# A change to a kernel

A Trainium2 kernel in raw Bass. Each change is traced through the code before it is run; then its result is given, and at the end why.

## The inputs

From the reference program:

~~~python
D_MODEL = 1024
BATCH = 1
SEQ = 256
DEPTH = 2
HEAD_DIM = 64
N_HEADS_SB = 8
N_HEADS_RET = 8
N_HEADS_SWA = 16
N_KV_SWA = 4
WINDOW = 128
Q_BLOCK = 128
RET_CHUNK = 128
ROPE_THETA = 10000.0
N_GROUPS = 4
EXPERTS_PER_GROUP = 8
N_EXPERTS = N_GROUPS * EXPERTS_PER_GROUP
TOP_K_IN_GROUP = 2
D_EXPERT = 512
MOE_BLOCK = 256
EPS = 1e-6
W_SB = N_HEADS_SB * HEAD_DIM
W_RET = N_HEADS_RET * HEAD_DIM
IN_AB = 3 * W_SB + 4 * W_RET
OUT_AB = W_SB + W_RET
W_Q_SWA = N_HEADS_SWA * HEAD_DIM
W_KV_SWA = N_KV_SWA * HEAD_DIM
IN_C = W_Q_SWA + 2 * W_KV_SWA
N_EVEN = (DEPTH + 1) // 2
N_ODD = DEPTH // 2
kernel_name = 'hybrid_sb_retnet_swa_hmoe'
_drawn_inputs = setup_inputs
def setup_inputs(seed: int = 0) -> dict:
    key = jax.random.key(seed)
    ks = jax.random.split(key, 20)
    f32 = jnp.float32
    nrm = lambda k, shape, fan_in: jax.random.normal(k, shape, f32) * (fan_in ** -0.5)
    return {
        'x': jax.random.normal(ks[0], (BATCH, SEQ, D_MODEL), f32),
        'attn_norm_g': 1.0 + 0.02 * jax.random.normal(ks[1], (DEPTH, D_MODEL), f32),
        'ffn_norm_g': 1.0 + 0.02 * jax.random.normal(ks[2], (DEPTH, D_MODEL), f32),
        'w_in_ab': nrm(ks[3], (N_EVEN, D_MODEL, IN_AB), D_MODEL),
        'w_out_ab': nrm(ks[4], (N_EVEN, OUT_AB, D_MODEL), OUT_AB),
        'ret_gn_g': 1.0 + 0.02 * jax.random.normal(ks[5], (N_EVEN, W_RET), f32),
        'w_in_c': nrm(ks[6], (N_ODD, D_MODEL, IN_C), D_MODEL),
        'b_in_c': 0.02 * jax.random.normal(ks[7], (N_ODD, IN_C), f32),
        'sinks': 0.5 * jax.random.normal(ks[8], (N_ODD, N_HEADS_SWA), f32),
        'w_out_c': nrm(ks[9], (N_ODD, W_Q_SWA, D_MODEL), W_Q_SWA),
        'b_out_c': 0.02 * jax.random.normal(ks[10], (N_ODD, D_MODEL), f32),
        'w_group': nrm(ks[11], (DEPTH, D_MODEL, N_GROUPS), D_MODEL),
        'w_expert_router': nrm(ks[12], (DEPTH, D_MODEL, N_EXPERTS), D_MODEL),
        'w_gate': nrm(ks[13], (DEPTH, N_EXPERTS, D_MODEL, D_EXPERT), D_MODEL),
        'w_up': nrm(ks[14], (DEPTH, N_EXPERTS, D_MODEL, D_EXPERT), D_MODEL),
        'w_down': nrm(ks[15], (DEPTH, N_EXPERTS, D_EXPERT, D_MODEL), D_EXPERT),
        'final_norm_g': 1.0 + 0.02 * jax.random.normal(ks[16], (D_MODEL,), f32),
    }
def setup_inputs(seed=0):
    import zlib
    import numpy as np
    out = dict(_drawn_inputs(seed))
    spreads = {}
    factors = {'sinks': 4.896, 'final_norm_g': 2.864}
    for name, (base, spread) in spreads.items():
        noise = np.random.default_rng([zlib.crc32(name.encode()), seed]).standard_normal(out[name].shape)
        drawn = base * np.exp(spread * noise) if base else spread * noise
        out[name] = __import__('jax').numpy.asarray(drawn.astype(out[name].dtype))
    for name, factor in factors.items():
        out[name] = (out[name] * factor).astype(out[name].dtype)
    return out
~~~

## The kernel

This version passes the check below. Parts that the changes do not touch are left out, as marked.

~~~python
from contextlib import ExitStack
import numpy as np
import concourse.bass as bass
from concourse import mybir
F32 = mybir.dt.float32
I32 = mybir.dt.int32
ALU = mybir.AluOpType
ACT = mybir.ActivationFunctionType
AX_X = mybir.AxisListType.X
P = 128
D = 1024
S = 256
NB = S // P
KD = D // P
HD = 64
HALF = 512
DEPTH = 2
SB_HEADS = 8
SB_GROUPS = SB_HEADS // 2
RET_HEADS = 8
TRI = 384
AB_IN = 7
AB_UNITS = AB_IN + 2
SWA_HEADS = 16
KV_HEADS = 4
C_IN = 3
C_UNITS = C_IN + 2
EXPERTS = 32
GROUPS = 4
PER_GROUP = EXPERTS // GROUPS
DE = 512
MH = DE // P
CAP = 64
PASSES = S // CAP
PAIRS = EXPERTS // 2
ROUTER = GROUPS + EXPERTS
RING = 6
# ... lines 38 to 46 stand in the diff
    inv = f32(10000.0) ** (-np.arange(0, HD, 2, dtype=f32) / f32(HD))
    ang = np.arange(S, dtype=f32)[:, None] * inv[None, :]
# ... lines 49 to 69 stand in the diff
            return ctx.enter_context(nc.semaphore(name))
        ring = sb("ring", [P, RING, UNIT])
        h = sb("h", [P, NB, D])
# ... lines 73 to 87 stand in the diff
        gate_all = sb("gate_all", [P, NB, PASSES * EXPERTS])
        tmp = sb("tmp", [P, 800])
        rounds = sb("rounds", [1, DEPTH, 2], I32)
        arena = sb("arena", [P, 16800])
        pos = [0]
        def carve(*shape, at=None):
            n = int(np.prod(shape))
            lo = pos[0] if at is None else at
            if at is None:
                pos[0] += n
            assert lo + n <= 16800
            v = arena[:, lo:lo + n]
# ... lines 100 to 104 left out
        sb_qT, sb_kT, sb_v = carve(SB_GROUPS, S), carve(SB_GROUPS, S), carve(NB, HALF)
        sb_w = carve(4, TRI)
        r_q, r_k, r_v, r_gate = (carve(NB, HALF) for _ in range(4))
        rope_a, rope_b = carve(NB, HALF), carve(NB, HALF)
        r_w = carve(2, TRI)
        catT = carve(KD, S)
        decay = carve(RET_HEADS, S)
# ... lines 112 to 115 left out
        c_q, c_k, c_v = carve(NB, D), carve(NB, KV_HEADS * 2 * HD), carve(NB, KV_HEADS * HD)
        c_in, c_a, c_b = carve(NB, HALF), carve(NB, HALF), carve(NB, HALF)
        c_kT = carve(KV_HEADS, S)
        c_s, c_p, c_pT = carve(2, TRI), carve(2, TRI), carve(2, TRI)
        c_o = carve(NB, D)
        c_min, c_sum, c_den = (carve(SWA_HEADS, NB) for _ in range(3))
        c_bin, c_bout = carve(C_IN * HALF), carve(D)
        c_qT = hnT
        attT = carve(KD, S, at=0)
        pos[0] = 0
        pick, pick_w = carve(NB, P), carve(NB, P)
        xeT = carve(KD, P)
        e_silu, e_h, e_hT = carve(DE), carve(DE), carve(MH, P)
        e_y = carve(D)
        pick_wT = carve(S)
        final_gain = carve(D, at=15700)
        spent = [0]
        def small(*shape):
            n = int(np.prod(shape))
# ... lines 135 to 141 left out
        logits = small(NB, ROUTER)
        g_max, g_sum, g_prob, g_best = (small(NB) for _ in range(4))
        g_less, g_exp, g_score, g_hot = (small(NB, GROUPS) for _ in range(4))
        e_all = small(NB, GROUPS, PER_GROUP)
        e_log, e_less, e_score, e_hot1, e_rest, e_hot2 = (small(NB, PER_GROUP) for _ in range(6))
        e_max, e_best, e_max2, e_ratio, e_den, gate1, gate2 = (small(NB) for _ in range(7))
        e_gate1, e_gate2, e_gates, e_both = (small(NB, PER_GROUP) for _ in range(4))
        chosen, gates, rank = (small(NB, GROUPS, PER_GROUP) for _ in range(3))
        fullest, fullest_all = small(1), small(1)
# ... lines 151 to 170 stand in the diff
        rooted = sem("rooted")
        rms_done = sem("rms_done")
        turned = sem("turned")
        normed = sem("normed")
        h_done = sem("h_done")
        out_ready = sem("out_ready")
        out_done = sem("out_done")
        ab = {n: sem("ab_" + n) for n in (
            "used", "act_evac", "rope_mul", "roped", "z", "log1p", "softplus", "cum", "expw",
            "weights", "av", "cat", "rq_turned", "rk_turned", "rq", "rk", "inner", "decayed", "ret_o",
            "gn", "gn_var", "gn_root", "gn_turned", "gn_cat", "out")}
        ab_landed = [sem(f"ab_landed{i}") for i in range(RING)]
        cc = {n: sem("c_" + n) for n in (
            "used", "biased", "rope_swap", "roped", "k_turned", "k", "q_turned", "q", "scores", "masked",
            "prob", "sink", "sink_exp", "p_turned", "pT", "o", "o_norm", "o_turned", "att_act", "att_dve",
            "out", "bias_h")}
        c_landed = [sem(f"c_landed{i}") for i in range(C_UNITS)]
        moe = []
        for l in range(DEPTH):
            m = {n: sem(f"m{l}_{n}") for n in (
                "logits", "group_less", "group_exp", "second", "second_exp", "chosen", "ranked", "fullest",
                "fullest_row", "rounds", "gathered", "xe", "silu", "hidden", "h_turned", "hT",
                "pickT", "pickT_sb", "y_low", "y_high", "pick", "pick_w", "used", "combined")}
            m["landed"] = [sem(f"m{l}_landed{i}") for i in range(RING)]
            moe.append(m)
        x_v = x[0].rearrange("(b p) d -> p b d", p=P)
        out_v = out[0].rearrange("(b p) d -> p b d", p=P)
        w_ab_v = w_in_ab[0].rearrange("(p k) n -> p k n", k=KD)
        w_c_v = w_in_c[0].rearrange("(p k) n -> p k n", k=KD)
        wo_ab_v = w_out_ab[0].rearrange("(u c p) n -> u p c n", u=2, p=P)
        wo_c_v = w_out_c[0].rearrange("(u c p) n -> u p c n", u=2, p=P)
        C_COLS = [2 * HALF, 0, HALF]
        OUT_BANKS = [0, 1, 6, 7]
        def slot_in(s):
# ... lines 205 to 210 stand in the diff
            return bass.AP(v.tensor, v.offset, [[0, P], [1, n]])
        def per_head(v, heads):
            return v.rearrange("p (h a c) -> p h a c", h=heads, a=2)
        def swapped(v, heads):
            ps, pn = v.ap[0]
            return bass.AP(v.tensor, v.offset + HD // 2, [[ps, pn], [HD, heads], [-HD // 2, 2], [1, HD // 2]])
        def over_heads(v, heads):
            ps, pn = v.ap[0]
            return bass.AP(v.tensor, v.offset, [[ps, pn], [0, heads], [HD // 2, 2], [1, HD // 2]])
        def spread(v, n):
            return v.unsqueeze(len(v.shape)).broadcast_to([*v.shape, n])
# ... lines 222 to 227 left out
        def of_pair(t, i):
            return spread(t[:, :, bass.ds(2 * i, 2)], CAP)
        before2 = before.unsqueeze(1).broadcast_to([P, 2, P])
        def head_rows(t, head, chunk=None):
            off = (head % 2) * HD
            return t[off:off + HD, head // 2 if chunk is None else chunk, :]
        block = ctx.enter_context(nc.Block())
        @block.sync
        def _(sp):
            def expert_unit(l, e, kind):
                one = bass.ds(e, 1)
# ... lines 239 to 251 stand in the diff
                    for j in range(RING):
# ... lines 253 to 261 stand in the diff
                    sp.wait_ge(ab["used"], u - RING + 1)
                if u < AB_IN:
                    sp.dma_start(slot_in(s), w_ab_v[:, :, u * HALF:(u + 1) * HALF]).then_inc(ab_landed[s], 16)
# ... lines 265 to 281 stand in the diff
                sp.dma_start(out_v[:, b, :], hr[:, b].rearrange("p k c -> p (k c)")).then_inc(out_done, 16)
            sp.wait_ge(out_done, 16 * NB)
        @block.gpsimd
        def _(pool):
            steps = [0]
# ... lines 287 to 300 left out
            for v, dst in enumerate((r_q, r_k)):
                pool.wait_ge(ab["rope_mul"], v + 1)
                pool.tensor_tensor(flat(dst), flat(rope_a), flat(rope_b), ALU.add).then_inc(ab["roped"], 1)
            def experts(l):
                m = moe[l]
                def weighted(i):
                    pool.tensor_tensor(pair_rows(pick_w), pair_rows(pick), of_pair(gate_all, i),
                                       ALU.mult).then_inc(m["pick_w"], 1)
# ... lines 309 to 317 left out
            link(pool.tensor_scalar(flat(gn_rstd), flat(gn_sum), HD * EPS, None, ALU.add))
            pool.tensor_tensor(flat(gn_rstd), flat(gn_rstd), minus_half[:], ALU.pow).then_inc(ab["gn_root"], 1)
# ... lines 320 to 322 left out
            for u in range(C_IN):
                heads = SB_HEADS if u else KV_HEADS
                pool.wait_ge(cc["biased"], u + 1)
                if u:
                    pool.wait_ge(cc["roped"], u)
                for b in range(NB):
                    op = pool.tensor_tensor(per_head(c_b[:, b, 0:heads * HD], heads),
# ... lines 330 to 336 stand in the diff
            inverse_rms(3)
            experts(1)
            inverse_rms(4)
        @block.scalar
        def _(act):
            steps = [0]
            def link(op):
                steps[0] += 1
# ... lines 345 to 370 stand in the diff
                    op = act.activation(dst[j], bank[2 * (u % 2) + j][:], func, scale=scale)
                op.then_inc(ab["act_evac"], 1)
            def chunks(t):
                return [flat(t[:, 2 * j:2 * j + 2, :]) for j in range(2)]
            def blocks(t):
                return [t[:, b, :] for b in range(NB)]
            def log1p(g):
                act.wait_ge(ab["z"], g + 1)
                for s in range(2):
                    t = sb_w[:, 2 * (g % 2) + s, :]
                    link(act.activation(t, bank[4 + 2 * (g % 2) + s][:, 0:TRI], ACT.Abs))
                    link(act.activation(t, t, ACT.Exp, scale=-1.0))
                    act.activation(t, t, ACT.Ln, bias=1.0).then_inc(ab["log1p"], 1)
            def stick_weights(g):
                act.wait_ge(ab["cum"], g + 1)
                for s in range(2):
                    act.activation(sb_w[:, 2 * (g % 2) + s, :], bank[4 + 2 * (g % 2) + s][:, 0:TRI],
                                   ACT.Exp).then_inc(ab["expw"], 1)
            evac(0, chunks(sb_qT), ACT.Copy, HD ** -0.5)
# ... lines 390 to 402 left out
            for j in range(2):
                op = act.activation(flat(r_kT[:, 2 * j:2 * j + 2, :]), bank[4 + j][:], ACT.Copy)
            op.then_inc(ab["rk"], 1)
            def experts(l):
                m = moe[l]
# ... lines 408 to 411 left out
                def silu(i, first=False):
                    act.wait_ge(m["used"], 3 * i + 1)
# ... lines 414 to 416 left out
                def copy_hidden(i):
                    act.wait_ge(m["h_turned"], i + 1)
                    act.activation(flat(e_hT), bank[6][:], ACT.Copy).then_inc(m["hT"], 1)
                def copy_last(i):
                    act.wait_ge(m["used"], 3 * i)
                    act.activation(e_y[:, HALF:D], bank[5][:], ACT.Copy).then_inc(m["y_high"], 1)
                    act.wait_ge(m["pickT"], i)
                    act.activation(pick_wT, bank[7][:, 0:S], ACT.Copy).then_inc(m["pickT_sb"], 1)
# ... lines 425 to 427 left out
                n = act.value_load(rounds[0:1, l, 0:1], min_val=PAIRS, max_val=PAIRS * PASSES)
                with act.Fori(1, n) as i:
                    copy_last(i)
                    silu(i)
# ... lines 432 to 437 stand in the diff
            experts(0)
            mean_squares(2)
            def turn_in(done, n, dst, banks, scale, signal):
                act.wait_ge(done, n)
                for j in range(2):
                    op = act.activation(flat(dst[:, 2 * j:2 * j + 2, :]), bank[banks[j]][:], ACT.Copy, scale=scale)
                op.then_inc(signal, 1)
            def prob(t):
# ... lines 446 to 448 left out
                for b, cols in enumerate((slice(0, P), slice(P, TRI))):
# ... lines 450 to 457 left out
            turn_in(cc["q_turned"], 1, c_qT[:, 0:4, :], (4, 5), -(HD ** -0.5), cc["q"])
            for t in range(SWA_HEADS):
                if t == 6:
                    turn_in(cc["q_turned"], 2, c_qT[:, 4:8, :], (2, 3), -(HD ** -0.5), cc["q"])
                prob(t)
            for b in range(NB):
                act.wait_ge(cc["o_turned"], 2 * b + 2)
                act.activation(attT[:, 4:8, b * P:(b + 1) * P], bank[3 + 2 * b][:].rearrange("p (c n) -> p c n", c=4),
# ... lines 466 to 470 left out
        def _(pe):
            def turn(dst, src):
                return pe.transpose(dst, src, ident)
            def turn_normed(n):
                if n == 0:
                    pe.wait_ge(early_in, 16)
# ... lines 477 to 483 left out
            def project(dst, unit):
                for b in range(NB):
                    for k in range(KD):
                        op = pe.matmul(dst[b][:], hnT[:, k, b * P:(b + 1) * P], unit[:, k, :],
                                       start=(k == 0), stop=(k == KD - 1))
                return op
            turn_normed(0)
            def in_proj(u):
                s = u % RING
                pe.wait_ge(ab_landed[s], 16 * (u // RING + 1))
# ... lines 494 to 506 left out
                op.then_inc(ab["used"], 1)
# ... lines 508 to 531 left out
            def stick_values(g):
# ... lines 533 to 535 left out
                for s in range(2):
                    head = 2 * g + s
                    t = sb_w[:, 2 * (g % 2) + s, :]
                    rows = slice(s * HD, (s + 1) * HD)
                    v = [sb_v[:, b, head * HD:(head + 1) * HD] for b in range(NB)]
                    lo, hi = (bank[4 + 2 * (g % 2) + b][rows, TRI:HALF] for b in range(NB))
# ... lines 542 to 585 left out
            def ret_values(head):
                pe.wait_ge(ab["decayed"], head + 1)
                t = r_w[:, head % 2, :]
                cols = slice(head * HD, (head + 1) * HD)
                pe.matmul(bank[4][:, cols], t[:, 0:P], r_v[:, 0, cols], start=True, stop=True)
                pe.matmul(bank[5][:, cols], t[:, P:S], r_v[:, 0, cols], start=True, stop=False)
                pe.matmul(bank[5][:, cols], t[:, S:TRI], r_v[:, 1, cols], start=False,
                          stop=True).then_inc(ab["ret_o"], 1)
            inner(0)
            for head in range(1, RET_HEADS):
                inner(head)
                ret_values(head - 1)
            ret_values(RET_HEADS - 1)
            def out_proj(t, c, b, half, unit):
                return pe.matmul(bank[OUT_BANKS[2 * b + half]][:], t[:, c, b * P:(b + 1) * P],
                                 unit[:, c % 4, half * HALF:(half + 1) * HALF], start=(c == 0), stop=(c == KD - 1))
# ... lines 602 to 604 left out
            for b in range(NB):
                for half in range(2):
                    for c in range(4):
                        op = out_proj(catT, c, b, half, slot_out(1))
            op.then_inc(ab["used"], 1)
# ... lines 610 to 615 left out
            pe.wait_ge(ab["gn_cat"], 1)
            for b in range(NB):
                for half in range(2):
                    for c in range(4, 8):
                        op = out_proj(catT, c, b, half, slot_out(2))
# ... lines 621 to 627 stand in the diff
                                       router[:, l, k, :], start=(k == 0), stop=(k == KD - 1))
                op.then_inc(m["logits"], 1)
                pe.wait_ge(m["chosen"], 1)
                one = [chosen[:, b].rearrange("p g e -> p (g e)") for b in range(NB)]
                pe.matmul(bank[1][:, 0:EXPERTS], before, one[0], start=True, stop=True)
                pe.matmul(bank[1][:, EXPERTS:2 * EXPERTS], before, one[1], start=True, stop=False)
                pe.matmul(bank[1][:, EXPERTS:2 * EXPERTS], ones[:], one[0], start=False,
                          stop=True).then_inc(m["ranked"], 1)
                def gather(i):
                    pe.wait_ge(m["pick"], i + 1)
                    for k in range(KD):
                        for b in range(NB):
                            op = pe.matmul(of_block(bank[4 + k // 4], k % 4), hr[:, b, k, :], pick[:, b, :],
                                           start=(b == 0), stop=(b == NB - 1))
                    op.then_inc(m["gathered"], 1)
# ... lines 643 to 649 stand in the diff
                            op = pe.matmul(dst[rows, :], lhsT[:, q, rows], unit[s][:, q, cols],
                                           start=(q == 0), stop=(q == steps - 1))
                    return op
                def turn_weights(i):
                    pe.wait_ge(m["pick_w"], i)
# ... lines 655 to 658 left out
                def combine(i, first=False, last=False):
# ... lines 660 to 662 left out
                    for b in range(NB):
                        for half in range(2):
                            op = pe.matmul(bank[2 * b + half][:], pick_wT[:, b * P:(b + 1) * P],
                                           e_y[:, half * HALF:(half + 1) * HALF], start=first, stop=last,
                                           skip_group_check=True)
                    if last:
                        op.then_inc(m["combined"], 1)
                def pair(i, first=False, second=False, final=False):
# ... lines 671 to 675 left out
                    both(i, 0, bank[6], xeT, KD, slice(0, DE)).then_inc(m["used"], 1)
                    if not first:
                        pe.wait_ge(m["pickT_sb"], i)
                    both(i, 1, bank[7], xeT, KD, slice(0, DE)).then_inc(m["used"], 1)
# ... lines 680 to 693 left out
                    both(i, 2, bank[4], e_hT, MH, slice(0, HALF))
                    both(i, 2, bank[5], e_hT, MH, slice(HALF, D)).then_inc(m["used"], 1)
                gather(0)
                pe.wait_ge(m["fullest"], 1)
                pe.transpose(bank[2][0:1, 0:P], fullest, ident).then_inc(m["fullest_row"], 1)
# ... lines 699 to 702 left out
                last = pe.value_load(rounds[0:1, l, 1:2], min_val=PAIRS - 1, max_val=PAIRS * PASSES - 1)
                with pe.Fori(2, last) as i:
                    pair(i)
                pair(last, final=True)
                turn_weights(n)
                combine(n, last=True)
            turn_normed(1)
            experts(0)
            turn_normed(2)
            for u in range(C_IN):
# ... lines 713 to 719 stand in the diff
                    op = turn(bank[6 + c // 2][:, (c % 2) * S + b * P:(c % 2) * S + (b + 1) * P],
                              c_k[:, b, c * P:(c + 1) * P])
            op.then_inc(cc["k_turned"], 1)
            def turn_q(j, banks):
                pe.wait_ge(cc["roped"], j + 2)
                for c in range(4):
                    for b in range(NB):
                        lo = (c % 2) * S + b * P
                        op = turn(bank[banks[c // 2]][:, lo:lo + P],
                                  c_q[:, b, j * HALF + c * P:j * HALF + (c + 1) * P])
                op.then_inc(cc["q_turned"], 1)
            turn_q(0, (4, 5))
            def swa_scores(t):
# ... lines 733 to 737 left out
                if t == SWA_HEADS // 2:
# ... lines 739 to 742 left out
                pe.matmul(dst[:, P:TRI], qT[:, P:S], kT, start=True, stop=True).then_inc(cc["scores"], 1)
# ... lines 744 to 750 left out
            def swa_values(t):
# ... lines 752 to 757 left out
                pT, dst, cols = c_pT[:, t % 2, :], bank[g % 2], slice(g * HD, (g + 1) * HD)
                lo, hi = (dst[:, b * S + (t % 4) * HD:b * S + (t % 4 + 1) * HD] for b in range(NB))
                pe.matmul(lo, pT[:, 0:P], c_v[:, 0, cols], start=True, stop=True)
                pe.matmul(hi, pT[:, P:S], c_v[:, 0, cols], start=True, stop=False)
                pe.matmul(hi, pT[:, S:TRI], c_v[:, 1, cols], start=False, stop=True).then_inc(cc["o"], 1)
            for t in range(SWA_HEADS + 3):
                if t < SWA_HEADS:
                    swa_scores(t)
                if 2 <= t < SWA_HEADS + 2:
# ... lines 767 to 772 left out
            for b in range(NB):
                for c in range(KD):
# ... lines 775 to 777 left out
            for part in range(2):
                pe.wait_ge(c_landed[C_IN + part], 16)
                if part == 0:
                    pe.wait_ge(cc["att_dve"], 2)
                else:
                    pe.wait_ge(cc["att_act"], 2)
# ... lines 784 to 790 stand in the diff
            turn_normed(3)
            experts(1)
        @block.vector
        def _(dve):
# ... lines 795 to 799 left out
            def norm(n):
                for b in range(NB):
                    dve.wait_ge(rooted, NB * n + b + 1)
                    if n < 2 * DEPTH:
                        dve.tensor_scalar(hr[:, b].rearrange("p k c -> p c k"),
                                          h[:, b, :].rearrange("p (c k) -> p c k", k=KD), rstd[:, n, b:b + 1], None,
                                          ALU.mult).then_inc(rms_done, 1)
                    else:
# ... lines 808 to 814 stand in the diff
                        dve.tensor_tensor(hnT[:, 4 * q:4 * q + 4, b * P:(b + 1) * P],
                                          bank[4 + 2 * b + q][:].rearrange("p (k c) -> p k c", k=4),
                                          spread(gains[:, n, 4 * q:4 * q + 4], P), ALU.mult).then_inc(normed, 1)
            norm(0)
            spread_normed(0)
            def softplus(g):
                for s in range(2):
                    t = sb_w[:, 2 * (g % 2) + s, :]
                    dve.wait_ge(ab["log1p"], 2 * g + s + 1)
                    link(dve.scalar_tensor_tensor(out=t, in0=bank[4 + 2 * (g % 2) + s][:, 0:TRI], scalar=0.0, in1=t,
                                                  op0=ALU.max, op1=ALU.add))
                    dve.tensor_tensor(diagonal(t), diagonal(t), before2, ALU.mult).then_inc(ab["softplus"], 1)
            def causal_weights(g):
                for s in range(2):
                    t = sb_w[:, 2 * (g % 2) + s, :]
                    dve.wait_ge(ab["expw"], 2 * g + s + 1)
                    dve.scalar_tensor_tensor(out=diagonal(t), in0=diagonal(t), scalar=3e38, in1=before2, op0=ALU.min,
                                             op1=ALU.mult).then_inc(ab["weights"], 1)
            def concat(g):
                dve.wait_ge(ab["av"], g + 1)
                for b in range(NB):
                    op = dve.tensor_copy(catT[:, g, b * P:(b + 1) * P], bank[4 + 2 * (g % 2) + b][:, TRI:HALF])
                op.then_inc(ab["cat"], 1)
            def rotate(v):
                dve.wait_ge(ab["used"], 4 + v)
                if v:
                    dve.wait_ge(ab["roped"], v)
                for b in range(NB):
                    src = bank[2 * ((3 + v) % 2) + b][:]
                    dve.tensor_tensor(per_head(rope_a[:, b, :], 8), per_head(src, 8), over_heads(cos[:, b, :], 8), ALU.mult)
                    op = dve.tensor_tensor(per_head(rope_b[:, b, :], 8), swapped(src, 8), over_heads(sin[:, b, :], 8),
                                           ALU.mult)
# ... lines 847 to 857 left out
            softplus(3)
            concat(2)
            causal_weights(3)
            dve.wait_ge(ab["rq_turned"], 1)
            for j in range(2):
# ... lines 863 to 869 stand in the diff
                    dve.wait_ge(ab["ret_o"], head - 1)
                dve.tensor_tensor(r_w[:, head % 2, 0:S], bank[2 + head % 2][:, 0:S], decay[:, head, :], ALU.mult)
                dve.tensor_tensor(r_w[:, head % 2, S:TRI], bank[2 + head % 2][:, S:TRI], decay[:, head, 0:P],
                                  ALU.mult).then_inc(ab["decayed"], 1)
            dve.wait_ge(ab["ret_o"], RET_HEADS)
            by_head = [bank[4 + b][:].rearrange("p (h e) -> p h e", e=HD) for b in range(NB)]
            heads_of = [t.rearrange("p b (h e) -> p (b h) e", e=HD) for t in (r_c, r_sq)]
# ... lines 877 to 880 left out
            for b in range(NB):
                op = dve.scalar_tensor_tensor(out=r_c[:, b].rearrange("p (h e) -> p h e", e=HD), in0=spread(gn_sum[:, b], HD),
                                              scalar=-1.0 / HD, in1=by_head[b], op0=ALU.mult, op1=ALU.add)
            link(op)
            link(dve.tensor_tensor(flat(r_sq), flat(r_c), flat(r_c), ALU.mult))
            dve.tensor_reduce(sums, heads_of[1], AX_X, ALU.add).then_inc(ab["gn_var"], 1)
            dve.wait_ge(ab["gn_root"], 1)
            link(dve.scalar_tensor_tensor(out=heads_of[0], in0=heads_of[0], scalar=HD ** 0.5, in1=spread(rs, HD),
                                          op0=ALU.mult, op1=ALU.mult))
            dve.wait_ge(ab["act_evac"], 5)
            dve.tensor_tensor(flat(r_c), flat(r_c), flat(r_gate), ALU.mult).then_inc(ab["gn"], 1)
# ... lines 892 to 898 stand in the diff
                    cols = slice(half * HALF, (half + 1) * HALF)
                    op = dve.tensor_tensor(h[:, b, cols], h[:, b, cols], bank[banks[2 * b + half]][:], ALU.add)
                op.then_inc(h_done, 1)
            dve.wait_ge(ab["out"], 1)
            residual(0, OUT_BANKS)
            dve.wait_ge(ab["used"], AB_UNITS)
            residual(1, OUT_BANKS)
            def experts(l):
                m = moe[l]
                dve.wait_ge(m["logits"], 1)
                link(dve.tensor_copy(logits, bank[0][:, 0:NB * CAP].rearrange("p (b n) -> p b n", b=NB)[:, :, 0:ROUTER]))
                link(dve.tensor_reduce(g_max, logits[:, :, 0:GROUPS], AX_X, ALU.max))
                dve.tensor_tensor(g_less, logits[:, :, 0:GROUPS], spread(g_max, GROUPS), ALU.subtract).then_inc(m["group_less"], 1)
                dve.wait_ge(m["group_less"], 1)
                link(dve.scalar_tensor_tensor(out=g_score, in0=g_less, scalar=0.0,
                                              in1=first4.unsqueeze(1).broadcast_to([P, NB, GROUPS]),
                                              op0=ALU.is_ge, op1=ALU.mult))
                link(dve.tensor_reduce(g_best, g_score, AX_X, ALU.max))
                link(dve.tensor_tensor(g_hot, g_score, spread(g_best, GROUPS), ALU.is_equal))
                link(dve.tensor_tensor(e_all, logits[:, :, GROUPS:ROUTER].rearrange("p b (g e) -> p b g e", g=GROUPS),
                                       spread(g_hot, PER_GROUP), ALU.mult))
                link(dve.tensor_reduce(e_log, e_all.rearrange("p b g e -> p b e g"), AX_X, ALU.add))
                link(dve.tensor_reduce(e_max, e_log, AX_X, ALU.max))
                link(dve.tensor_tensor(e_less, e_log, spread(e_max, PER_GROUP), ALU.subtract))
                firsts = first8.unsqueeze(1).broadcast_to([P, NB, PER_GROUP])
                link(dve.scalar_tensor_tensor(out=e_score, in0=e_less, scalar=0.0, in1=firsts, op0=ALU.is_ge, op1=ALU.mult))
                link(dve.tensor_reduce(e_best, e_score, AX_X, ALU.max))
                link(dve.tensor_tensor(e_hot1, e_score, spread(e_best, PER_GROUP), ALU.is_equal))
                link(dve.scalar_tensor_tensor(out=e_rest, in0=e_hot1, scalar=-BIG, in1=e_less, op0=ALU.mult, op1=ALU.add))
                dve.tensor_reduce(e_max2, e_rest, AX_X, ALU.max).then_inc(m["second"], 1)
                dve.wait_ge(m["second"], 1)
                link(dve.tensor_tensor(e_less, e_rest, spread(e_max2, PER_GROUP), ALU.subtract))
                link(dve.scalar_tensor_tensor(out=e_score, in0=e_less, scalar=0.0, in1=firsts, op0=ALU.is_ge, op1=ALU.mult))
                link(dve.tensor_reduce(e_best, e_score, AX_X, ALU.max))
                link(dve.tensor_tensor(e_hot2, e_score, spread(e_best, PER_GROUP), ALU.is_equal))
# ... lines 934 to 936 left out
                dve.tensor_tensor(chosen, by_group(e_both), spread(g_hot, PER_GROUP), ALU.mult).then_inc(m["chosen"], 1)
# ... lines 938 to 949 left out
                rows = rank.rearrange("p b g e -> p b (g e)")
# ... lines 951 to 971 left out
                def hidden(i):
                    dve.wait_ge(m["silu"], i + 1)
                    dve.wait_ge(m["used"], 3 * i + 2)
                    dve.tensor_tensor(e_h, e_silu, bank[7][:], ALU.mult).then_inc(m["hidden"], 1)
                def copy_low(i):
                    dve.wait_ge(m["used"], 3 * i)
                    dve.tensor_copy(e_y[:, 0:HALF], bank[4][:]).then_inc(m["y_low"], 1)
# ... lines 979 to 981 left out
                for j in range(1, PASSES):
                    op = dve.tensor_scalar(more[0:1, j - 1:j], fullest_all[0:1], CAP * j + 0.5, float(PAIRS),
                                           ALU.is_ge, ALU.mult)
# ... lines 985 to 994 left out
                last = dve.value_load(rounds[0:1, l, 1:2], min_val=PAIRS - 1, max_val=PAIRS * PASSES - 1)
                with dve.Fori(1, last) as i:
# ... lines 997 to 1000 left out
                copy_low(last)
                hidden(last)
                copy_low(n)
                dve.wait_ge(m["combined"], 1)
                for b in range(NB):
# ... lines 1006 to 1016 stand in the diff
                w = heads * HD
                dve.wait_ge(cc["used"], u + 1)
                for b in range(NB):
                    op = dve.tensor_tensor(c_in[:, b, :], bank[2 * (u % 2) + b][:], c_bin[:, C_COLS[u]:C_COLS[u] + HALF],
# ... lines 1021 to 1025 left out
                for b in range(NB):
                    op = dve.tensor_tensor(per_head(c_a[:, b, 0:w], heads), per_head(c_in[:, b, 0:w], heads),
                                           over_heads(cos[:, b, :], heads), ALU.mult)
                link(op)
                dve.wait_ge(cc["rope_swap"], u + 1)
                if u:
                    op = dve.tensor_tensor(c_q[:, :, (u - 1) * HALF:u * HALF], c_a, c_b, ALU.add)
                else:
                    for copy in range(2):
                        for b in range(NB):
                            op = dve.tensor_tensor(
                                c_k[:, b].rearrange("p (h a c) -> p h a c", h=KV_HEADS, a=2)[:, :, copy, :],
                                c_a[:, b, 0:w].rearrange("p (h c) -> p h c", c=HD),
                                c_b[:, b, 0:w].rearrange("p (h c) -> p h c", c=HD), ALU.add)
                op.then_inc(cc["roped"], 1)
            def masked(t):
# ... lines 1042 to 1044 left out
                for b, cols in enumerate((slice(0, P), slice(P, TRI))):
                    op = dve.tensor_tensor_reduce(out=c_s[:, t % 2, cols], in0=bank[4 + t % 2][:, cols],
                                                  in1=swa_mask[:, cols], scale=1.0, scalar=sink_neg[:, t:t + 1],
                                                  op0=ALU.add, op1=ALU.min, accum_out=c_min[:, t, b:b + 1])
                op.then_inc(cc["masked"], 1)
                if t % 4 == 3:
                    dve.wait_ge(cc["masked"], t + 1)
                    dve.tensor_tensor(c_den[:, t - 3:t + 1, :], c_min[:, t - 3:t + 1, :],
                                      spread(sink_neg[:, t - 3:t + 1], NB), ALU.subtract).then_inc(cc["sink"], 1)
            def copy_p(t):
# ... lines 1055 to 1057 left out
                dve.tensor_copy(c_pT[:, t % 2, :], bank[6 + t % 2][:, 0:TRI]).then_inc(cc["pT"], 1)
            def normalise(g):
# ... lines 1060 to 1065 left out
                for b in range(NB):
                    op = dve.tensor_tensor(c_o[:, b, g * S:(g + 1) * S].rearrange("p (h e) -> p h e", e=HD),
                                           bank[g % 2][:, b * S:(b + 1) * S].rearrange("p (h e) -> p h e", e=HD),
                                           spread(c_den[:, hs, b], HD), ALU.mult)
                op.then_inc(cc["o_norm"], 1)
            for t in range(SWA_HEADS + 3):
                if t < SWA_HEADS:
                    masked(t)
                if 2 <= t < SWA_HEADS + 2:
# ... lines 1075 to 1078 left out
            for b in range(NB):
                dve.wait_ge(cc["o_turned"], 2 * b + 1)
                dve.tensor_copy(attT[:, 0:4, b * P:(b + 1) * P],
                                bank[2 + 2 * b][:].rearrange("p (c n) -> p c n", c=4)).then_inc(cc["att_dve"], 1)
            dve.wait_ge(cc["bias_h"], 1)
            dve.wait_ge(cc["out"], 1)
            residual(0, OUT_BANKS)
            dve.wait_ge(cc["used"], C_UNITS)
            residual(1, OUT_BANKS)
            norm(3)
# ... lines 1089 to 1102 stand in the diff
    return run_bass_kernel_spmd(nc, [arrays], core_ids=[0]).results[0]["out"]
~~~

## The check

Each version is built for the chip and then run in the instruction-level simulator with its race detector on. The run must end, and the outputs must be finite and agree with the reference within bounds. A version can fail by a data race, a semaphore race, a deadlock, NaN or inf, wrong values, a read of memory that it has not written, or a refusal by the build. The simulator fills memory that was never written with NaN and refuses most reads of bytes that still belong to an earlier tile.

## Change 1, to the kernel above

~~~diff
--- before.py
+++ after.py
@@ -38,9 +38,10 @@
 UNIT = 4096
 EPS = 1e-6
 BIG = 1e30
-EARLY = {"ident": 128, "before": 128, "neg_from": 128, "cos": NB * HD, "sin": NB * HD}
-LATE = {"decay": RET_HEADS * S, "swa_mask": TRI, "slots": CAP, "first4": GROUPS, "first8": PER_GROUP}
-def constant_tables():
+EARLY = {"gains": 2 * DEPTH * KD, "ident": 128, "before": 128, "neg_from": 128, "cos": NB * HD, "sin": NB * HD}
+LATE = {"router": DEPTH * KD * ROUTER, "gn_gain": 4, "swa_mask": TRI, "slots": CAP, "first4": GROUPS,
+        "first8": PER_GROUP}
+def tables(attn_norm_g, ffn_norm_g, ret_gn_g, w_group, w_expert_router):
     f32 = np.float32
     p, c = np.arange(P)[:, None], np.arange(P)[None, :]
     before = (p < c).astype(f32)
@@ -49,21 +50,24 @@
     cos, sin = np.cos(ang), np.sin(ang)
     cos2 = np.concatenate([cos, cos], 1).reshape(NB, P, HD).transpose(1, 0, 2).reshape(P, -1)
     sin2 = np.concatenate([-sin, sin], 1).reshape(NB, P, HD).transpose(1, 0, 2).reshape(P, -1)
-    early = np.concatenate([np.eye(P, dtype=f32), before, before - 1, cos2, sin2], 1)
+    gains = np.stack([attn_norm_g, ffn_norm_g], 1).reshape(2 * DEPTH, P, KD).transpose(1, 0, 2).reshape(P, -1)
+    early = np.concatenate([gains, np.eye(P, dtype=f32), before, before - 1, cos2, sin2], 1)
     log_g = np.log(f32(1.0) - f32(2.0) ** (f32(-5.0) - np.arange(RET_HEADS, dtype=f32)))
     ahead = np.arange(S, dtype=f32)[None, None, :] - np.arange(P, dtype=f32)[:, None, None]
     decay = np.where(ahead >= 0, np.exp(log_g[None, :, None] * np.maximum(ahead, 0)), 0) * HD ** -0.5
     diag = np.where(c <= p, 0, BIG)
     swa = np.concatenate([diag, np.where(c > p, 0, BIG), diag], 1)
     row = np.concatenate([np.arange(CAP), np.arange(GROUPS, 0, -1), np.arange(PER_GROUP, 0, -1)])
-    late = np.concatenate([decay.reshape(P, -1), swa, np.tile(row, (P, 1))], 1)
-    return early.astype(f32), late.astype(f32)
-def hybrid_trunk(nc, x, attn_norm_g, ffn_norm_g, w_in_ab, w_out_ab, ret_gn_g, w_in_c, b_in_c, sinks,
-                 w_out_c, b_out_c, w_group, w_expert_router, w_gate, w_up, w_down, final_norm_g,
-                 early_table, late_table, out):
+    router = np.concatenate([w_group, w_expert_router], 2).reshape(DEPTH, P, KD, ROUTER)
+    router = router.transpose(1, 0, 2, 3).reshape(P, -1)
+    gn_gain = ret_gn_g[0].reshape(4, P).T
+    late = np.concatenate([router, gn_gain, swa, np.tile(row, (P, 1))], 1)
+    return early.astype(f32), late.astype(f32), decay.reshape(P, -1).astype(f32)
+def hybrid_trunk(nc, x, w_in_ab, w_out_ab, w_in_c, b_in_c, sinks, w_out_c, b_out_c, w_gate, w_up, w_down,
+                 final_norm_g, early_table, late_table, decay_table, out):
     ctx = ExitStack()
     with ctx:
-        ctx.enter_context(nc.allow_non_contiguous_dma(reason="small per-partition gains and router rows"))
+        ctx.enter_context(nc.allow_non_contiguous_dma(reason="rows of sinks and biases for every partition"))
         def sb(name, shape, dt=F32):
             return ctx.enter_context(nc.sbuf_tensor(name, shape, dt))
         def sem(name):
@@ -73,15 +77,12 @@
         hr = sb("hr", [P, NB, KD, P])
         hnT = sb("hnT", [P, KD, S])
         early = sb("early", [P, sum(EARLY.values())])
-        late = sb("late", [P, CAP + GROUPS + PER_GROUP + TRI])
+        late = sb("late", [P, sum(LATE.values())])
         ones = sb("ones", [P, P])
         neg_ones = sb("neg_ones", [P, P])
         minus_half = sb("minus_half", [P, NB * RET_HEADS])
-        gains = sb("gains", [P, 2 * DEPTH, KD])
-        gn_gain = sb("gn_gain", [P, 4])
         sinks_b = sb("sinks_b", [P, SWA_HEADS])
         sink_neg = sb("sink_neg", [P, SWA_HEADS])
-        router = sb("router", [P, DEPTH, KD, ROUTER])
         ms = sb("ms", [P, 2 * DEPTH + 1, NB])
         rstd = sb("rstd", [P, 2 * DEPTH + 1, NB])
         rank_all = sb("rank_all", [P, NB, PASSES * EXPERTS])
@@ -151,20 +152,21 @@
         more = small(PASSES - 1)
         gn_sum, gn_rstd = small(NB, RET_HEADS), small(NB, RET_HEADS)
         spot = {}
-        lo = 0
-        for name, n in EARLY.items():
-            spot[name] = early[:, lo:lo + n]
-            lo += n
+        for table, parts in ((early, EARLY), (late, LATE)):
+            lo = 0
+            for name, n in parts.items():
+                spot[name] = table[:, lo:lo + n]
+                lo += n
+        gains = spot["gains"].rearrange("p (n k) -> p n k", k=KD)
         ident, before, neg_from = spot["ident"], spot["before"], spot["neg_from"]
         cos = spot["cos"].rearrange("p (b c) -> p b c", b=NB)
         sin = spot["sin"].rearrange("p (b c) -> p b c", b=NB)
-        swa_mask = late[:, 0:TRI]
-        slots = late[:, TRI:TRI + CAP]
-        first4 = late[:, TRI + CAP:TRI + CAP + GROUPS]
-        first8 = late[:, TRI + CAP + GROUPS:TRI + CAP + GROUPS + PER_GROUP]
+        router = spot["router"].rearrange("p (l k n) -> p l k n", l=DEPTH, k=KD)
+        gn_gain, swa_mask, slots = spot["gn_gain"], spot["swa_mask"], spot["slots"]
+        first4, first8 = spot["first4"], spot["first8"]
         bank = [ctx.enter_context(nc.psum_tensor(f"bank{i}", [P, HALF], F32)) for i in range(8)]
         x_in, early_in, late_in = sem("x_in"), sem("early_in"), sem("late_in")
-        small_in, bias_in = sem("small_in"), sem("bias_in")
+        decay_in, bias_in = sem("decay_in"), sem("bias_in")
         ones_set = sem("ones_set")
         dve_step, act_step, pool_step = sem("dve_step"), sem("act_step"), sem("pool_step")
         squares = sem("squares")
@@ -205,6 +207,10 @@
             return ring[:, s, :].rearrange("p (k n) -> p k n", k=KD)
         def slot_out(s):
             return ring[:, s, :].rearrange("p (c n) -> p c n", c=4)
+        def c_slot(u):
+            return (AB_UNITS + u) % RING
+        def moe_slot(l, j):
+            return (AB_UNITS + l * C_UNITS + j) % RING
         def flat(v):
             return v.rearrange("p a b -> p (a b)")
         def row_bcast(v, n):
@@ -239,13 +245,13 @@
                 if kind < 2:
                     return (w_gate, w_up)[kind][l, one].rearrange("a (p k) n -> p (a k) n", k=KD)
                 return w_down[l, one].rearrange("a (m p) n -> p (a m) n", p=P)
-            def expert_slot(j):
-                return slot_in(j) if j < 4 else slot_out(j)
+            def expert_slot(l, j):
+                return (slot_in if j < 4 else slot_out)(moe_slot(l, j))
             def experts(l, slot_free):
                 m = moe[l]
                 for j in range(RING):
                     slot_free(j)
-                    sp.dma_start(expert_slot(j), expert_unit(l, j % 2, j // 2)).then_inc(m["landed"][j], 16)
+                    sp.dma_start(expert_slot(l, j), expert_unit(l, j % 2, j // 2)).then_inc(m["landed"][j], 16)
                 sp.wait_ge(m["rounds"], 1)
                 last = sp.value_load(rounds[0:1, l, 1:2], min_val=PAIRS - 1, max_val=PAIRS * PASSES - 1)
                 with sp.Fori(0, last) as i:
@@ -253,9 +259,10 @@
                         e = ((i + 1) % PAIRS) * 2 + j % 2
                         sp.compute_val(e * (D * DE) * 4)
                         sp.wait_ge(m["used"], 3 * i + (j // 2 + 1))
-                        sp.dma_start(expert_slot(j), expert_unit(l, e, j // 2)).then_inc(m["landed"][j], 16)
+                        sp.dma_start(expert_slot(l, j), expert_unit(l, e, j // 2)).then_inc(m["landed"][j], 16)
                 return last
-            sp.dma_start(h[:], x_v).then_inc(x_in, 16)
+            for b in range(NB):
+                sp.dma_start(h[:, b, :], x_v[:, b, :]).then_inc(x_in, 16)
             for u in range(AB_UNITS):
                 s = u % RING
                 if u >= RING:
@@ -265,17 +272,19 @@
                 else:
                     sp.dma_start(slot_out(s), wo_ab_v[u - AB_IN]).then_inc(ab_landed[s], 16)
             def after_ab(j):
-                sp.wait_ge(ab["used"], (j if j + RING >= AB_UNITS else j + RING) + 1)
+                sp.wait_ge(ab["used"], AB_UNITS - RING + j + 1)
             def after_c(j):
-                if j < C_UNITS:
-                    sp.wait_ge(cc["used"], j + 1)
+                if j == 0:
+                    sp.wait_ge(moe[0]["used"], 3 * last + 3)
+                else:
+                    sp.wait_ge(cc["used"], j)
             last = experts(0, after_ab)
             for u in range(C_UNITS):
                 sp.wait_ge(moe[0]["used"], 3 * last + (u // 2 + 1))
                 if u < C_IN:
-                    sp.dma_start(slot_in(u), w_c_v[:, :, C_COLS[u]:C_COLS[u] + HALF]).then_inc(c_landed[u], 16)
+                    sp.dma_start(slot_in(c_slot(u)), w_c_v[:, :, C_COLS[u]:C_COLS[u] + HALF]).then_inc(c_landed[u], 16)
                 else:
-                    sp.dma_start(slot_out(u), wo_c_v[u - C_IN]).then_inc(c_landed[u], 16)
+                    sp.dma_start(slot_out(c_slot(u)), wo_c_v[u - C_IN]).then_inc(c_landed[u], 16)
             experts(1, after_c)
             for b in range(NB):
                 sp.wait_ge(out_ready, b + 1)
@@ -330,7 +339,7 @@
                                             swapped(c_in[:, b, 0:heads * HD], heads),
                                             over_heads(sin[:, b, :], heads), ALU.mult)
                 op.then_inc(cc["rope_swap"], 1)
-            pool.wait_ge(bias_in, 48)
+            pool.wait_ge(bias_in, 64)
             for b in range(NB):
                 op = pool.tensor_tensor(h[:, b, :], h[:, b, :], c_bout, ALU.add)
             op.then_inc(cc["bias_h"], 1)
@@ -345,26 +354,17 @@
                 op.then_inc(act_step, 1)
                 act.wait_ge(act_step, steps[0])
             act.dma_start(early[:], early_table).then_inc(early_in, 16)
-            for l in range(DEPTH):
-                for j, g in ((0, attn_norm_g), (1, ffn_norm_g)):
-                    act.dma_start(gains[:, 2 * l + j, :], g[l].rearrange("(p k) -> p k", k=KD)).then_inc(small_in, 16)
-                act.dma_start(router[:, l, :, 0:GROUPS],
-                              w_group[l].rearrange("(p k) n -> p k n", k=KD)).then_inc(small_in, 16)
-                act.dma_start(router[:, l, :, GROUPS:ROUTER],
-                              w_expert_router[l].rearrange("(p k) n -> p k n", k=KD)).then_inc(small_in, 16)
-            act.dma_start(gn_gain[:], ret_gn_g[0].rearrange("(c p) -> p c", p=P)).then_inc(small_in, 16)
-            act.dma_start(sinks_b[:], row_bcast(sinks, SWA_HEADS)).then_inc(small_in, 16)
-            act.dma_start(flat(decay), late_table[:, 0:RET_HEADS * S]).then_inc(late_in, 16)
-            act.dma_start(late[:], late_table[:, RET_HEADS * S:]).then_inc(late_in, 16)
             def mean_squares(n):
                 for b in range(NB):
                     if n == 0:
-                        act.wait_ge(x_in, 16)
+                        act.wait_ge(x_in, 16 * (b + 1))
                     else:
                         act.wait_ge(h_done, NB * (n - 1) + b + 1)
                     act.activation(flat(hr[:, b]), h[:, b, :], ACT.Square, scale=D ** -0.5,
                                    accum_out=ms[:, n, b:b + 1]).then_inc(squares, 1)
             mean_squares(0)
+            act.dma_start(late[:], late_table).then_inc(late_in, 16)
+            act.dma_start(flat(decay), decay_table).then_inc(decay_in, 16)
             def evac(u, dst, func, scale):
                 act.wait_ge(ab["used"], u + 1)
                 for j in range(2):
@@ -432,6 +432,7 @@
                     copy_hidden(i)
                 copy_last(n)
             mean_squares(1)
+            act.dma_start(sinks_b[:], row_bcast(sinks, SWA_HEADS)).then_inc(bias_in, 16)
             act.dma_start(c_bin, row_bcast(b_in_c, C_IN * HALF)).then_inc(bias_in, 16)
             act.dma_start(c_bout, row_bcast(b_out_c, D)).then_inc(bias_in, 16)
             act.dma_start(final_gain, row_bcast(final_norm_g, D)).then_inc(bias_in, 16)
@@ -621,7 +622,7 @@
                 op.then_inc(ab["out"] if b == 0 else ab["used"], 1)
             def experts(l):
                 m = moe[l]
-                pe.wait_ge(small_in, 160)
+                pe.wait_ge(late_in, 16)
                 for b in range(NB):
                     for k in range(KD):
                         op = pe.matmul(bank[0][:, b * CAP:b * CAP + ROUTER], hnT[:, k, b * P:(b + 1) * P],
@@ -643,7 +644,7 @@
                 def both(i, kind, dst, lhsT, steps, cols):
                     for s in range(2):
                         pe.wait_ge(m["landed"][2 * kind + s], 16 * (i + 1))
-                    unit = [(slot_out if kind == 2 else slot_in)(2 * kind + s) for s in range(2)]
+                    unit = [(slot_out if kind == 2 else slot_in)(moe_slot(l, 2 * kind + s)) for s in range(2)]
                     for q in range(steps):
                         for s in range(2):
                             rows = slice(s * CAP, (s + 1) * CAP)
@@ -713,7 +714,7 @@
                 pe.wait_ge(c_landed[u], 16)
                 if u == 2:
                     pe.wait_ge(cc["biased"], 1)
-                project(bank[2 * (u % 2):2 * (u % 2) + 2], slot_in(u)).then_inc(cc["used"], 1)
+                project(bank[2 * (u % 2):2 * (u % 2) + 2], slot_in(c_slot(u))).then_inc(cc["used"], 1)
             pe.wait_ge(cc["roped"], 1)
             for c in range(4):
                 for b in range(NB):
@@ -784,7 +785,7 @@
                 for b in range(NB):
                     for half in range(2):
                         for c in range(4 * part, 4 * part + 4):
-                            op = out_proj(attT, c, b, half, slot_out(C_IN + part))
+                            op = out_proj(attT, c, b, half, slot_out(c_slot(C_IN + part)))
                     if part and b == 0:
                         op.then_inc(cc["out"], 1)
                 op.then_inc(cc["used"], 1)
@@ -808,7 +809,7 @@
                         dve.scalar_tensor_tensor(out=flat(hr[:, b]), in0=h[:, b, :], scalar=rstd[:, n, b:b + 1],
                                                  in1=final_gain, op0=ALU.mult, op1=ALU.mult).then_inc(out_ready, 1)
             def spread_normed(n):
-                dve.wait_ge(small_in, 160)
+                dve.wait_ge(early_in, 16)
                 for b in range(NB):
                     for q in range(2):
                         dve.wait_ge(turned, 4 * n + 2 * b + q + 1)
@@ -863,7 +864,7 @@
                 op = dve.tensor_copy(flat(r_qT[:, 2 * j:2 * j + 2, :]), bank[2 + j][:])
             op.then_inc(ab["rq"], 1)
             concat(3)
-            dve.wait_ge(late_in, 32)
+            dve.wait_ge(decay_in, 16)
             for head in range(RET_HEADS):
                 dve.wait_ge(ab["inner"], head + 1)
                 if head >= 2:
@@ -892,7 +893,7 @@
             dve.wait_ge(ab["gn_turned"], 1)
             for b in range(NB):
                 op = dve.tensor_tensor(catT[:, 4:8, b * P:(b + 1) * P], bank[2 + b][:].rearrange("p (c n) -> p c n", c=4),
-                                       spread(gn_gain[:], P), ALU.mult)
+                                       spread(gn_gain, P), ALU.mult)
             op.then_inc(ab["gn_cat"], 1)
             def residual(b, banks):
                 for half in range(2):
@@ -1006,11 +1007,11 @@
                     residual(b, [0, 1, 2, 3])
             norm(1)
             spread_normed(1)
-            dve.wait_ge(late_in, 32)
+            dve.wait_ge(late_in, 16)
             experts(0)
             norm(2)
             spread_normed(2)
-            dve.wait_ge(bias_in, 48)
+            dve.wait_ge(bias_in, 64)
             link(dve.tensor_scalar(sink_neg[:], sinks_b[:], -1.0, None, ALU.mult))
             for u in range(C_IN):
                 heads = SB_HEADS if u else KV_HEADS
@@ -1089,14 +1090,16 @@
             spread_normed(3)
             experts(1)
             norm(4)
-_INS = ["x", "attn_norm_g", "ffn_norm_g", "w_in_ab", "w_out_ab", "ret_gn_g", "w_in_c", "b_in_c", "sinks",
-        "w_out_c", "b_out_c", "w_group", "w_expert_router", "w_gate", "w_up", "w_down", "final_norm_g"]
+_INS = ["x", "w_in_ab", "w_out_ab", "w_in_c", "b_in_c", "sinks", "w_out_c", "b_out_c", "w_gate", "w_up",
+        "w_down", "final_norm_g"]
+_TABLED = ["attn_norm_g", "ffn_norm_g", "ret_gn_g", "w_group", "w_expert_router"]
 def kernel(**inputs):
     import concourse.bacc as bacc
     from concourse.bass_utils import run_bass_kernel_spmd
     nc = bacc.Bacc("TRN2", target_bir_lowering=False, num_devices=1)
     arrays = {f"in_{name}": np.ascontiguousarray(inputs[name]) for name in _INS}
-    arrays["early_table"], arrays["late_table"] = constant_tables()
+    arrays["early_table"], arrays["late_table"], arrays["decay_table"] = tables(
+        *(np.asarray(inputs[name]) for name in _TABLED))
     args = [nc.dram_tensor(name, a.shape, F32, kind="ExternalInput").ap() for name, a in arrays.items()]
     args.append(nc.dram_tensor("out", (1, S, D), F32, kind="ExternalOutput").ap())
     hybrid_trunk(nc, *args)
~~~

### Trace

1. The hunks in order.
   - Tables: `gains` joins EARLY; `router` and `gn_gain` join LATE; `decay` gets its own table.
   - SBUF: `late` grows and three buffers go. `spot` now covers both tables.
   - Semaphores: `small_in` becomes `decay_in`.
   - `c_slot` and `moe_slot` rotate the ring; `expert_slot`, the C loads, `both`, the C projections and C output projection use them, and the waits in `after_ab` and `after_c` change.
   - The `x` load becomes two DMAs on `x_in`, and ACT waits `16 * (b + 1)`.
   - ACT's small DMAs go; `late` and `decay` load after `mean_squares(0)`; the sinks load joins `bias_in`, whose waits go from 48 to 64.
   - Waits: PE `late_in` 16 in `experts`; DVE `early_in` 16, `decay_in` 16, and `late_in` 16 before `experts(0)`.
   - `kernel` passes the new tables.

2. Table layout. EARLY is 32 + 128*3 + 128 + 128 = 672 columns, and the concatenation order is gains, eye, before, before - 1, cos, sin, which matches the dict. LATE is 2*8*36 = 576, then 4, 384, 64, 4, 8: 1040 columns, in the order router, gn_gain, swa, row. `gains` has shape (4, 128, 8) turned to (128, 4, 8), so index n = 2l + j matches the stack on axis 1. The old load used `"(p k) -> p k"`, the same split. `router` gives [p, l, k, n] with groups first, as before. `gn_gain` is `reshape(4, P).T`, the old `"(c p) -> p c"`. SBUF: `late` +580, `early` +32, minus gains 32, gn_gain 4, router 576, a net of zero. The contents agree.

3. Ring for the first expert layer. Do the loads overwrite a unit in use? `moe_slot(0, j)` for j = 0..5 is 3, 4, 5, 0, 1, 2. The AB units in those slots last were 3, 4, 5, 6, 7, 8. `after_ab(j)` waits 9 - 6 + j + 1 = 4 + j: 4 for unit 3, 7 for unit 6, 9 for unit 8. The output projection reads `slot_out(1)` and `slot_out(2)`, units 7 and 8, and increments `used` after each. Every slot is free when refilled.

4. Ring for C. `c_slot(u)` for u = 0..4 is 3, 4, 5, 0, 1, equal to `moe_slot(0, u)`. The wait `3 * last + (u // 2 + 1)` asks for kind 0 for u = 0, 1, kind 1 for u = 2, 3, kind 2 for u = 4. Those are the kinds j // 2 that held the slots in the final pair. PE reads `slot_in(c_slot(u))` and `slot_out(c_slot(C_IN + part))`, the same slots.

5. Ring for the second expert layer. `moe_slot(1, j)` is 2, 3, 4, 5, 0, 1. Slot 2 held unit j = 5 of layer 0, kind 2, and `after_c(0)` waits `3 * last + 3`. Slots 3, 4, 5, 0, 1 held C units 0..4, and `after_c(j)` waits `cc["used"]` >= j, that is 1..5. `last` in that closure is the outer one from `experts(0, after_ab)`, bound before `experts(1, after_c)`. In the loops, the slot is fixed per j, and `used >= 3 * i + j // 2 + 1` guards it for i = 0, a middle i and the last. PE's `both` uses `moe_slot(l, 2 * kind + s)` with the same view rule. The rotation holds.

6. The split load of `x`. Writers: `sp.dma_start(h[:, b, :], x_v[:, b, :]).then_inc(x_in, 16)` for b = 0, 1, issued one after the other with no wait between. Reader: `act.wait_ge(x_in, 16 * (b + 1))`, values 16 then 32, before a Square that reads `h[:, b, :]`. Does 16 mean that block 0 has landed? The Trainium skill (DMA: Bandwidth & Descriptors) says a DMA raises its semaphore by single increments as its engines finish independently, and that when two DMAs in flight share a semaphore a wait can pass on the later one's early completions. Here 128 partitions give 16 engines each. Ten increments from block 0 and six from block 1 make 16 with block 0 incomplete. Issue order on SP does not remove this. So the wait at 16 can be met by different increments, and the read of `h[:, 0, :]` is not ordered behind its write. The old text waited for 16 from a single DMA. The second wait at 32 is a total and is sound. This one does not close.

7. `decay` and `late` on ACT. DVE waits `decay_in` 16 before `decay[:, head, :]`: one DMA, sound. Who orders `gn_gain`? It now lies in `late`, written by `act.dma_start(late[:], late_table).then_inc(late_in, 16)`. DVE reads it in `spread(gn_gain, P)` after `ab["gn_turned"]`. DVE's printed `late_in` wait comes later, after `spread_normed(1)`, and PE's is in `experts`, later too. The removed `small_in` 160 wait used to cover `gn_gain`. The `decay` DMA follows `late` on the same queue, but the skill says completion is not FIFO per issuing engine, so `decay_in` does not cover `late`. Some DVE lines between are left out; the printed ones hold no such wait. A data race follows on the printed lines, though `late` probably lands long before that read.

8. Other moved waits. `early_in` 16 in `spread_normed` is one DMA and covers `gains`. PE `late_in` 16 covers `router`, read right after. DVE's `late_in` 16 comes before `experts(0)`, so `slots`, `first4`, `first8` and later `swa_mask` are covered. `bias_in` has four DMAs, sinks, c_bin, c_bout and final_gain, so 64 is the total; both printed waits read 64, and `sinks_b` is read after DVE's. These close.

9. Forecast. Layout, ring rotation and totals hold. Two faults remain: the partial wait on `x_in`, met at ACT's first wait on every schedule as a matter of structure, and the unordered `gn_gain` read much later in the first layer. The earlier one is a semaphore that two in-flight DMAs both raise, with a wait at an intermediate value, so a semaphore race is the likeliest first failure; a data race report is the next likeliest.

Verdict before the run: it fails with a semaphore race (chance of passing: 6 in 100).

### Result

The version failed with a semaphore race.

~~~text
SemaphoreRace: Activation (I-359) waits for semaphore $100 x_in >= 16, which can be met by SP (I-52) (incremented it to 16) and also by SP (I-53) (incremented it to 32): on hardware the wait may pass after either.
~~~

## Trying a fix

Step 6 found it: I-52 and I-53 are SP's two `h[:, b, :]` loads, and I-359 is ACT's `x_in` >= 16. Each load needs its own semaphore. Step 7's `gn_gain` read also needs a DVE `late_in` wait ahead of it.

~~~diff
--- before.py
+++ after.py
@@ -166,5 +166,6 @@
         first4, first8 = spot["first4"], spot["first8"]
         bank = [ctx.enter_context(nc.psum_tensor(f"bank{i}", [P, HALF], F32)) for i in range(8)]
-        x_in, early_in, late_in = sem("x_in"), sem("early_in"), sem("late_in")
+        x_in = [sem(f"x_in{b}") for b in range(NB)]
+        early_in, late_in = sem("early_in"), sem("late_in")
         decay_in, bias_in = sem("decay_in"), sem("bias_in")
         ones_set = sem("ones_set")
@@ -263,5 +264,5 @@
                 return last
             for b in range(NB):
-                sp.dma_start(h[:, b, :], x_v[:, b, :]).then_inc(x_in, 16)
+                sp.dma_start(h[:, b, :], x_v[:, b, :]).then_inc(x_in[b], 16)
             for u in range(AB_UNITS):
                 s = u % RING
@@ -358,5 +359,5 @@
                 for b in range(NB):
                     if n == 0:
-                        act.wait_ge(x_in, 16 * (b + 1))
+                        act.wait_ge(x_in[b], 16)
                     else:
                         act.wait_ge(h_done, NB * (n - 1) + b + 1)
@@ -891,4 +892,5 @@
             dve.wait_ge(ab["act_evac"], 5)
             dve.tensor_tensor(flat(r_c), flat(r_c), flat(r_gate), ALU.mult).then_inc(ab["gn"], 1)
+            dve.wait_ge(late_in, 16)
             dve.wait_ge(ab["gn_turned"], 1)
             for b in range(NB):
~~~

Each `x_in[b]` has one DMA behind it, so 16 means that block has landed. The added `late_in` wait orders `gn_gain` behind its only load, which waits on nothing from DVE, so no deadlock arises. One more semaphore is used. The residual risk is a left-out line that names `x_in`, or a fault in the ring rotation or moved waits that the first stop hid; the printed counts for both hold. Chance of passing: 88 in 100.

The patched version passed the check.

The pass confirms that the patched version has no race the check can see; it was not run on a chip. Separate `x_in[b]` semaphores cure the fault and keep the split load. "Each load needs its own semaphore" is too strict: one shared `x_in` with a wait for 32 before both reads would also end the race, but block 0's Square would then wait for block 1 as well. The cause's "also needs a DVE `late_in` wait" is false: `decay_in` at 16, which DVE already waits for, covers `late` too, as the hindsight shows. That wait is extra order on a chip.

## Why change 1 failed

The deciding rule comes from the message and the skill page that step 6 names: an intermediate count of a semaphore shared by two DMAs in flight does not tell which has landed. A chip could therefore square stale data (not run). The wait for 32 was sound, being the total. Before the change one DMA raised `x_in`, so 16 was its full count.

The trace in hindsight. The forecast was right, and step 6 decided it by the true cause. Step 7 is false where it says "`decay_in` does not cover `late`". Completion out of issue order concerns a later DMA that does not use all the engines of the earlier one. Both loads here span 128 partitions, so they use 16 engines each, and are issued by ACT one after the other. Each engine's increment lands after that engine's earlier writes, so `decay_in` at 16 follows all of `late`. Its "A data race follows on the printed lines" also falls, and step 9 repeats the error in "Two faults remain". The patched version adds a `late_in` wait there, so its pass does not test this point. The pass fits the ring rotation of steps 3 to 5.

To carry over. When several DMAs share a semaphore, check every wait below the total of the increments that can be in flight. Such an intermediate count does not tell which DMA has landed. An increment that the wait did not count is safe only when it is ordered after the wait or after the increments that the wait counted.
